# A change to a kernel

A Trainium2 kernel in raw Bass. Each change is traced through the code before it is run; then its result is given, and at the end why.

## The inputs

From the reference program:

~~~python
D_MODEL = 1024
BATCH = 1
SEQ = 2048
DEPTH = 2
DEC_BATCH = 8
DEC_SEQ = 4
PAST_LEN = 4096
PAGE_SIZE = 128
N_MIXERS = 2
N_A = (DEPTH + 1) // 2
N_B = DEPTH // 2
D_PLE = 256
EPS = 1e-6
D_RNN = D_MODEL
N_LRU_BLOCKS = 8
LRU_BLOCK = D_RNN // N_LRU_BLOCKS
CONV_W = 4
LRU_C = 8.0
HEAD_DIM = 64
N_HEADS = D_MODEL // HEAD_DIM
N_KV = N_HEADS // 4
GROUP = N_HEADS // N_KV
Q_W = N_HEADS * HEAD_DIM
KV_W = N_KV * HEAD_DIM
D_ATT = Q_W
WINDOW = 128
BLOCK = 128
ALIBI_MAX = 8.0
NEG_INF = -1e30
kernel_name = 'hybrid_rglru_swa_sink_decoder_step'
_drawn_inputs = setup_inputs
def setup_inputs(seed: int = 0) -> dict:
    key = jax.random.key(seed)
    ks = jax.random.split(key, 26)
    def nrm(k, shape, scale):
        return jax.random.normal(k, shape, jnp.float32) * scale
    a0 = jax.random.uniform(ks[20], (N_A, D_RNN), jnp.float32, 0.9, 0.999)
    s0 = a0 ** (1.0 / LRU_C)
    return {
        'x_prompt': nrm(ks[0], (BATCH, SEQ, D_MODEL), 1.0),
        'x_sample': nrm(ks[1], (DEC_BATCH, DEC_SEQ, D_MODEL), 1.0),
        'p_prompt': nrm(ks[2], (DEPTH, BATCH, SEQ, D_PLE), 1.0),
        'p_sample': nrm(ks[3], (DEPTH, DEC_BATCH, DEC_SEQ, D_PLE), 1.0),
        'state_lru_h': nrm(ks[4], (N_A, DEC_BATCH, D_RNN), 0.5),
        'state_conv': nrm(ks[5], (N_A, DEC_BATCH, CONV_W - 1, D_RNN), 1.0),
        'cache_k': nrm(ks[6], (N_B, DEC_BATCH, WINDOW, N_KV, HEAD_DIM), 1.0),
        'cache_v': nrm(ks[7], (N_B, DEC_BATCH, WINDOW, N_KV, HEAD_DIM), 1.0),
        'norm_g': 1.0 + nrm(ks[8], (DEPTH, D_MODEL), 0.02),
        'final_norm_g': 1.0 + nrm(ks[9], (D_MODEL,), 0.02),
        'ple_norm_g': 1.0 + nrm(ks[10], (DEPTH, D_MODEL), 0.02),
        'w_ple_gate': nrm(ks[11], (DEPTH, D_MODEL, D_MODEL), D_MODEL ** -0.5),
        'w_ple_proj': nrm(ks[12], (DEPTH, D_PLE, D_MODEL), D_PLE ** -0.5),
        'w_in_a': nrm(ks[13], (N_A, D_MODEL, 2 * D_RNN), D_MODEL ** -0.5),
        'conv_w_a': nrm(ks[14], (N_A, CONV_W, D_RNN), CONV_W ** -0.5),
        'conv_b_a': nrm(ks[15], (N_A, D_RNN), 0.01),
        'w_rgate': nrm(ks[16], (N_A, N_LRU_BLOCKS, LRU_BLOCK, LRU_BLOCK), LRU_BLOCK ** -0.5),
        'b_rgate': nrm(ks[17], (N_A, D_RNN), 0.01),
        'w_igate': nrm(ks[18], (N_A, N_LRU_BLOCKS, LRU_BLOCK, LRU_BLOCK), LRU_BLOCK ** -0.5),
        'b_igate': nrm(ks[19], (N_A, D_RNN), 0.01),
        'lru_lambda': jnp.log(s0) - jnp.log1p(-s0),
        'w_out_a': nrm(ks[21], (N_A, D_RNN, D_MODEL), D_RNN ** -0.5),
        'w_in_b': nrm(ks[22], (N_B, D_MODEL, Q_W + 2 * KV_W + D_ATT), D_MODEL ** -0.5),
        'sinks': nrm(ks[23], (N_B, N_HEADS), 0.5),
        'w_out_b': nrm(ks[24], (N_B, D_ATT, D_MODEL), D_ATT ** -0.5),
    }
def setup_inputs(seed=0):
    import zlib
    import numpy as np
    out = dict(_drawn_inputs(seed))
    spreads = {}
    factors = {'final_norm_g': 8.11, 'ple_norm_g': 29.313, 'b_rgate': 8.0, 'b_igate': 8.0, 'sinks': 7.054}
    for name, (base, spread) in spreads.items():
        noise = np.random.default_rng([zlib.crc32(name.encode()), seed]).standard_normal(out[name].shape)
        drawn = base * np.exp(spread * noise) if base else spread * noise
        out[name] = jnp.asarray(drawn.astype(out[name].dtype))
    for name, factor in factors.items():
        out[name] = (out[name] * factor).astype(out[name].dtype)
    return out
~~~

## The kernel

This version passes the check below. Parts that the changes do not touch are left out, as marked.

~~~python
from contextlib import ExitStack
import concourse.bass as bass
from concourse import mybir
F32 = mybir.dt.float32
F32R = mybir.dt.float32r
U32 = mybir.dt.uint32
ALU = mybir.AluOpType
ACT = mybir.ActivationFunctionType
AX_X = mybir.AxisListType.X
D = 1024
KT = D // 128
SEQ = 2048
# ... lines 13 to 26 left out
CHUNK_BLOCKS = (4, 3, 3, 3, 3)
CHUNKS = len(CHUNK_BLOCKS)
# ... lines 29 to 33 left out
assert BLK * sum(CHUNK_BLOCKS) == SEQ and T1 <= T0 <= 512 and NSEQ == 8 and ST == 4
# ... lines 35 to 50 left out
FLAT = max(flat_of(g) for g in range(CHUNKS))
# ... lines 52 to 54 left out
ORDER = [("X", 0), ("X", 1), ("X", 2)]
for _n in range(5):
    ORDER += [("G", _n), ("X", _n + 3)]
ORDER += [("G", 5), ("G", 6), ("G", 7)]
O0 = len(ORDER)
ORDER += [("O", m) for m in range(KT)]
Z0 = len(ORDER)
for _m in range(KT):
    ORDER += [("Z", _m), ("P", _m)]
L1 = len(ORDER)
ORDER += [("k", 0), ("k", 1), ("v", 0), ("v", 1)]
Q1 = len(ORDER)
ORDER += [("q", m) for m in range(KT)]
G1 = len(ORDER)
ORDER += [("g", m) for m in range(KT)]
O1 = len(ORDER)
ORDER += [("o", m) for m in range(KT)]
Z1 = len(ORDER)
for _m in range(KT):
    ORDER += [("z", _m), ("p", _m)]
NBLK = len(ORDER)
AT = {b: c for c, b in enumerate(ORDER)}
RING, STAGE = 4, 2
O_WIDE = 3
# ... lines 79 to 85 stand in the diff
    return pairs[:1] + ["samples"] + pairs[1:] if g == SAMPLES else pairs
PRE = [int(g > 0) for g in range(CHUNKS)]
TANH_LAG = [1 + int(g == SAMPLES) for g in range(CHUNKS)]
def filled_in(g, j):
    return j - PRE[g]
def value_step(g, t):
    last_pair = (CHUNK_BLOCKS[g] * (t // 2 + 1) - 1) // 2
    return max(entries_of(g).index(last_pair) + 2, filled_in(g, t) + TANH_LAG[g] + 1)
def tiles_in(g, i):
    return [t for t in range(KT) if value_step(g, t) == i]
def last_step(g):
    return value_step(g, KT - 1)
for _g in range(CHUNKS):
    assert units_of(_g) % 2 == 0
    for _j in range(3, KT):
        assert value_step(_g, _j - 3) <= filled_in(_g, _j) + TANH_LAG[_g]
EARLY_SCORES = {4: 0, 5: 1}
RI_BEFORE = {2: 0, 3: 1}
RI_BEFORE.update({2 * n: n for n in range(2, KT)})
# ... lines 105 to 109 left out
BANK, BEFORE = {}, {}
_held, _turn = {}, 0
for _g in range(CHUNKS):
    _turn = 1
    for _c, (_kind, _m) in enumerate(ORDER):
        if _kind in "Pp":
            BANK[_g, _c] = 6 + _m % 2
        elif _kind == "g":
            BANK[_g, _c], _turn = BANK_GATE, 2
        else:
            BANK[_g, _c] = _turn % RING_BANKS
            _turn += 1
        BEFORE[_g, _c] = _held.get(BANK[_g, _c])
        _held[BANK[_g, _c]] = (_g, _c)
BANK_MS, BANK_FIN, BANK_O = 3, 6, 3
BANK_BUSY, BANK_SPREAD = 5, (3, 4)
def score_bank(u):
# ... lines 127 to 132 stand in the diff
    return max(same[0 if is_small(j) else STAGE - 1], j - 2 * STAGE)
def norms_to(g, n):
    return 5 * g + n + int(g == 0 and n == 0)
def head_at(tile, par):
    return 4 * (2 * (tile // 4) + par) + tile % 4
def slope(head):
    return 2.0 ** (-8.0 * (head + 1) / NH)
V_G0, V_G1, V_P0, V_P1, V_FIN = 0, 8, 16, 24, 32
V_CW, V_CB, V_BR, V_BI, V_LAM, V_SINK, V_SINKS = 40, 72, 80, 88, 96, 104, 120
NVEC = V_SINKS + 2 * SG
N_IN0, N_FIN, N_PL0, N_IN1, N_PL1 = range(5)
class Stage:
    def __init__(self, nc, ctx, name, per=0, head=0, step=1):
        self.sem = ctx.enter_context(nc.semaphore(name))
        self.head, self.step = head, step
        per = per if isinstance(per, list) else [per] * CHUNKS
        self.past = [sum(per[:g]) for g in range(CHUNKS + 1)]
    def at(self, g, n):
        value = (self.head + self.past[g] + n) * self.step
        assert value > 0
        return value
def build(nc, A):
    ctx = ExitStack()
    with ctx:
        base = 16512
        place = [base]
        def sb_at(name, shape, dt, offset):
            return nc.alloc_sbuf_tensor_at(name, [128] + list(shape), dt, offset=offset)
        def sb(name, shape, dt=F32):
# ... lines 162 to 164 left out
            off = place[0]
            place[0] += (n + 31) // 32 * 32
            return sb_at(name, shape, dt, off)
        H = sb("resid", [KT * T0])
        a_at = place[0]
# ... lines 170 to 175 left out
        p_at = place[0]
# ... lines 177 to 179 left out
        assert 4 * NSEQ * NKV * HD <= 16 * T0
        W = sb("w_split", [RING, 2, KT, 128], F32R)
        ws_at = place[0]
        WS = sb("w_stage", [STAGE, KT, 128])
        WSS = sb("w_stage_small", [2, 128])
        KS = sb_at("ks", [2, NSEQ, SW], F32, ws_at)
        assert 8 * NSEQ * SW <= place[0] - ws_at
# ... lines 187 to 190 left out
        t_at = place[0]
# ... lines 192 to 197 left out
        TR2, AA2, TH2, TI2 = (sb_at(name, [FLAT], F32, p_at + 4 * FLAT * i)
                              for i, name in enumerate(("gate_r2", "decay2", "decay_th2", "gate_i2")))
        assert 16 * FLAT <= 16 * T0
# ... lines 201 to 203 left out
        assert 64 * (BLK + 1) <= 8256 and 8256 + 4 * max(CHUNK_BLOCKS) * NKV * HD <= 12352
        assert 12352 + 16 * (SKEYS + 1) <= place[0] - t_at
# ... lines 206 to 209 left out
        assert 16384 <= place[0] - t_at and 16 * T0 <= place[0] - t_at
# ... lines 211 to 214 left out
        sq_at = place[0]
# ... lines 216 to 219 left out
        assert 64 * BLK <= place[0] - sq_at
# ... lines 221 to 234 left out
        assert KT * T1 + 512 + KT * STOK <= KT * T0
# ... lines 236 to 248 left out
        assert LASTB * BLK == tokens_of(CHUNKS - 1)
        assert place[0] <= nc.sbuf_usable_end, place[0]
        WCB = nc.dram_tensor("w_cache", [NBLK - 2 * KT, 128, 2, KT, 128], F32, kind="Internal").ap()
        WCS = nc.dram_tensor("w_cache_small", [2 * KT, 128, 2, 2, 128], F32, kind="Internal").ap()
        PSUM = ctx.enter_context(nc.psum_tensor("psum", [128, 8, 512], F32))
        def bank(g, c):
            return PSUM[:, BANK[g, c], 0:tokens_of(g)]
        def resid(g):
            return H[:, 0:KT * tokens_of(g)].rearrange("p (k t) -> p k t", k=KT)
        def p_stage(g):
            return PS_[:, 0:2 * tokens_of(g)].rearrange("p (k t) -> p k t", k=2)
        def two(ap):
            return ap.rearrange("p (a s) -> p a s", a=2)
        def state_at(g):
            return prompt_of(g) + PAD
        def samples(ap):
            return ap.rearrange("p (s t) -> p s t", t=ST)
        def segments(ap):
            return ap.rearrange("p (s w) -> p s w", w=SEG)
        def staged(j):
# ... lines 269 to 276 stand in the diff
            return [t[:, 0:flat_of(g)] for t in ((TR2, AA2, TH2, TI2) if n % 2 else (TR, AA, TH, TI))]
        def stage(name, per=0, head=0, step=1):
            return Stage(nc, ctx, name, per, head, step)
        in_groups = [int(seqs_of(g) > 0) for g in range(CHUNKS)]
        after_first = [int(g > 0) for g in range(CHUNKS)]
        units = [units_of(g) for g in range(CHUNKS)]
        events = [units_of(g) + in_groups[g] for g in range(CHUNKS)]
        consts_in = stage("consts_in", step=16)
        memset_done = stage("memset_done")
        dve_setup = stage("dve_setup")
        act_setup = stage("act_setup")
        w_in = [stage(f"w_in{i}", step=16) for i in range(STAGE)]
# ... lines 289 to 296 stand in the diff
                for i in range(2)]
        h_in = stage("h_in", [pieces_of(g) * f for g, f in enumerate(after_first)], step=16)
        vec_in = stage("vec_in", step=16)
        first_in = [stage(f"first_in{i}", step=16) for i in range(X_PARTS)]
        state_in = stage("state_in", [2 * f for f in in_groups], step=16)
        state_out = stage("state_out", [2 * f for f in in_groups], step=16)
        p_in = stage("p_in", [2 * pieces_of(g) for g in range(CHUNKS)], step=16)
        masked = stage("masked", after_first)
        bias_in = stage("bias_in", step=16)
        q_clear = stage("q_clear", in_groups)
        ks_in = stage("ks_in", [2 * f for f in in_groups], step=16)
        kv_out = stage("kv_out", [(2 + NSEQ) * f for f in in_groups], step=16)
        k_out = stage("k_out", step=16)
        y_out = stage("y_out", [pieces_of(g) for g in range(CHUNKS)], step=16)
        end_out = stage("end_out", step=16)
        ops = ("in0", "y0", "pl0", "in1", "y1", "pl1")
        hi = {o: stage(o + "_hi", KT) for o in ops}
        lo = {o: stage(o + "_lo", KT) for o in ops}
# ... lines 315 to 346 left out
        p_ready = stage("p_ready", events)
        t_done = stage("t_done", events)
        pt_ready = stage("pt_ready", events)
        pt_old = stage("pt_old", units)
        sink_set = stage("sink_set", units)
        v_step = stage("v_step", 1)
        pairs = [units_of(g) // 2 for g in range(CHUNKS)]
        o_done = stage("o_done", [pairs[g] + in_groups[g] for g in range(CHUNKS)])
        o_read = stage("o_read", pairs)
        silu_done = stage("silu_done", 2 * KT)
        os_read = stage("os_read", in_groups)
        carry_done = stage("carry_done", 1)
        dve_chain = stage("dve_chain")
        act_chain = stage("act_chain")
        SAMPLE_EVENT = 2
        def event(g, u):
            return u + int(in_groups[g] and u >= SAMPLE_EVENT)
# ... lines 364 to 379 stand in the diff
                if is_small(c):
                    sp.dma_start(WSS[:], A["w_small"][SIZE_INDEX[c]]).then_inc(w_small_in.sem, 16)
                else:
                    s = SIZE_INDEX[c] % STAGE
                    sp.dma_start(WS[:, s, :, :], A["w_big"][SIZE_INDEX[c]]).then_inc(w_in[s].sem, 16)
# ... lines 385 to 391 stand in the diff
                return ap[:, :, TP:TP + STOK]
            def load_tokens(g, dst, src, sem):
                tp = prompt_of(g)
                sp.dma_start(dst[:, :, 0:tp], prompt_in(src, g)).then_inc(sem, 16)
                if seqs_of(g):
                    sp.dma_start(dst[:, :, tp:tokens_of(g)], samples_in(src, g)).then_inc(sem, 16)
            def store_tokens(g, dst, src, sem):
                tp = prompt_of(g)
                sp.dma_start(prompt_in(dst, g), src[:, :, 0:tp]).then_inc(sem, 16)
                if seqs_of(g):
                    sp.dma_start(samples_in(dst, g), src[:, :, tp:tokens_of(g)]).then_inc(sem, 16)
            def load_x(g, k):
                if k >= 2:
                    sp.wait_ge(lo["in0"].sem, lo["in0"].at(g, k - 1))
                load_tokens(g, XS[:, k % 2:k % 2 + 1, :], x[:, k:k + 1, :], x_in[k % 2].sem)
            def load_states(g):
                sp.dma_start(CST[:], A["conv_state"][0]).then_inc(state_in.sem, 16)
                sp.dma_start(HST[:], A["h_state"][0]).then_inc(state_in.sem, 16)
            def load_bias(i, quad):
                rows, sinks = A["bias_s"], A["vec"]
                to, at = slice(32 * i + 8 * quad, 32 * i + 8 * quad + 8), slice(32 * quad, 32 * quad + 8)
                if i == 0 and quad == 0:
                    sp.wait_ge(masked.sem, masked.at(0, 1))
                sp.dma_start(TBS[to], rows[at, :, 0:WIN]).then_inc(bias_in.sem, 16)
                sp.dma_start(SNK[to], sinks[at, V_SINKS:V_SINKS + 2 * SG]
                             .rearrange("p (a s) -> p a s", a=2)[:, :, 0:2]).then_inc(bias_in.sem, 16)
                for grp in range(2):
                    n = ST * (4 * grp + i)
                    sp.dma_start(TBN[to, :, grp, n:n + ST], rows[at, :, WIN:SW]).then_inc(bias_in.sem, 16)
# ... lines 421 to 439 stand in the diff
                        if LATE <= c < NBLK - 1:
                            keep_weights(c + 1)
                    if c == 11 and g:
                        sp.wait_ge(y_fin.sem, y_fin.at(g - 1, KT))
                        store_tokens(g - 1, y, resid(g - 1), y_out.sem)
                    if c == 14 and g:
                        sp.wait_ge(y_out.sem, y_out.at(g - 1, pieces_of(g - 1)))
                        load_tokens(g, resid(g), x, h_in.sem)
                    if c == O0 + 4:
                        sp.wait_ge(proj_done.sem, proj_done.at(g, O0 + 1))
                        load_tokens(g, p_stage(g), p0, p_in.sem)
                        if seqs_of(g):
                            sp.dma_start(A["h_state_out"][0], HSO[:]).then_inc(state_out.sem, 16)
                            sp.dma_start(A["conv_state_out"][0], CSO[:]).then_inc(state_out.sem, 16)
                    if c == L1 + 3 and seqs_of(g):
                        sp.wait_ge(proj_done.sem, proj_done.at(g, L1))
                        sp.dma_start(KS[:, :, :, 0:WIN], A["k_cache"][0]).then_inc(ks_in.sem, 16)
                        sp.dma_start(VS[:], A["v_cache"][0]).then_inc(ks_in.sem, 16)
# ... lines 458 to 470 left out
                    if c == O1 + 4:
                        sp.wait_ge(proj_done.sem, proj_done.at(g, O1 + 1))
# ... lines 473 to 482 left out
            g = CHUNKS - 1
# ... lines 484 to 486 left out
            sp.dma_start(A["v_out"], V[:, 0, :]).then_inc(end_out.sem, 16)
            for k in range(LAST_GP, KT, 2):
                sp.wait_ge(y_fin.sem, y_fin.at(g, k + 2 - LAST_GP))
                store_tokens(g, y[:, k:k + 2, :], resid(g)[:, k:k + 2, :], end_out.sem)
            sp.wait_ge(y_fin_gp.sem, LAST_GP)
            store_tokens(g, y[:, 0:LAST_GP, :], resid(g)[:, 0:LAST_GP, :], end_out.sem)
            sp.wait_ge(end_out.sem, (3 + (1 + (KT - LAST_GP) // 2) * pieces_of(g)) * 16)
            sp.wait_ge(y_out.sem, y_out.at(g, 0))
            sp.wait_ge(state_out.sem, state_out.at(CHUNKS, 0))
            sp.wait_ge(kv_out.sem, kv_out.at(CHUNKS, 0))
            sp.wait_ge(k_out.sem, 16)
        @block.gpsimd
        def _(pool):
            def split_low(g, j):
                if g or j not in GPSIMD_LOWS:
                    return
                n = 2 if is_small(j) else KT
# ... lines 504 to 511 stand in the diff
                if k >= 2:
                    pool.wait_ge(added[o].sem, added[o].at(g, k - 1))
                nc.gpsimd.tensor_tensor(acc, acc, square_of(g, o, k), ALU.add).then_inc(added[o].sem, 1)
            def y_value(g, o, i, t):
                tp, tt = prompt_of(g), tokens_of(g)
                pool.wait_ge(silu_done.sem, silu_done.at(g, i + 1))
                if o == "y1":
                    nb = blocks_of(g)
                    pool.wait_ge(o_read.sem, o_read.at(g, (nb * (t // 2) + nb - 1) // 2 + 1))
                tg = TG[:, t % 3]
                ins = nc.gpsimd.tensor_tensor(tg[:, 0:tp], tg[:, 0:tp], LR[:, t % 4, 0:tp], ALU.mult)
                if seqs_of(g) and o == "y0":
                    ins = nc.gpsimd.tensor_tensor(samples(tg[:, tp:tt]), samples(tg[:, tp:tt]),
                                                  segments(LR[:, t % 4, state_at(g):flat_of(g)])[:, :, PREV:], ALU.mult)
                elif seqs_of(g):
                    ins = nc.gpsimd.tensor_tensor(tg[:, tp:tt], tg[:, tp:tt], OS[:, t, :], ALU.mult)
                ins.then_inc(y_val[o].sem, 1)
            def y_low(g, o, t, dst_lo, dst_hi):
                tt = tokens_of(g)
                pool.wait_ge(hi[o].sem, hi[o].at(g, t + 1))
                nc.gpsimd.tensor_tensor(dst_lo[:, t, 0:tt], TG[:, t % 3, 0:tt], dst_hi[:, t, 0:tt].bitcast(F32),
                                        ALU.subtract).then_inc(lo[o].sem, 1)
# ... lines 534 to 544 left out
            def attention(g):
                steps = entries_of(g)
                for i in range(last_step(g) + 1):
# ... lines 548 to 557 left out
                    if 0 < i + PRE[g] < KT:
                        split_low(g, G1 + i + PRE[g] + AHEAD)
# ... lines 560 to 564 left out
            for g in range(CHUNKS):
                last = g == CHUNKS - 1
                for c in range(NBLK):
                    kind, m = ORDER[c - 1] if c else ("-", 0)
                    if kind == "G":
                        y_value(g, "y0", m, m)
                        y_low(g, "y0", m, Blo, Bhi)
                        split_low(g, c + AHEAD)
                        continue
                    if kind == "g":
                        if m == 0:
                            attention(g)
                        if m == KT - 1:
                            split_low(g, c + AHEAD)
                        continue
                    sum_first = m and kind in "Oo" or kind in "Pp" or kind in "Zz" and m == KT - 1
                    if not sum_first:
                        split_low(g, c + AHEAD)
# ... lines 583 to 588 left out
                    if kind in "Zz" and m == KT - 1:
# ... lines 590 to 595 left out
                    if sum_first:
                        split_low(g, c + AHEAD)
                    if kind == "k":
                        kn = slice(BLK, BLK + prompt_of(g))
                        pool.wait_ge(k_hi.sem, k_hi.at(g, m + 1))
                        nc.gpsimd.tensor_tensor(Klo[:, m, kn], K[:, m, 0:prompt_of(g)], Khi[:, m, kn].bitcast(F32),
                                                ALU.subtract).then_inc(k_lo.sem, 1)
# ... lines 603 to 605 left out
                    if kind == "q" and m == 2:
# ... lines 607 to 611 left out
                        if g == CHUNKS - 1:
# ... lines 613 to 615 left out
                        nc.gpsimd.tensor_tensor(VD[:, 0:nb, :], V[:, 0:nb, :], V[:, 1:nb + 1, :],
                                                ALU.subtract).then_inc(v_step.sem, 1)
                    if kind == "q":
                        tp = prompt_of(g)
                        pool.wait_ge(q_hi.sem, q_hi.at(g, m + 1))
                        nc.gpsimd.tensor_tensor(Alo[:, m, 0:tp], Q[:, m, 0:tp], Ahi[:, m, 0:tp].bitcast(F32),
                                                ALU.subtract).then_inc(q_lo.sem, 1)
                if not last:
                    add_square(g, "fin", KT - 1)
            g, t = CHUNKS - 1, tokens_of(CHUNKS - 1)
            pool.wait_ge(y_scaled.sem, LAST_GP)
            pool.wait_ge(spread_copied.sem, 1)
            for k in range(LAST_GP):
                nc.gpsimd.tensor_tensor(resid(g)[:, k, :], resid(g)[:, k, :], R[:, 0:t],
                                        ALU.mult).then_inc(y_fin_gp.sem, 1)
        @block.scalar
        def _(act):
            chain = [0]
            def link(ins):
                chain[0] += 1
                ins.then_inc(act_chain.sem, 1)
                act.wait_ge(act_chain.sem, chain[0])
            def split_high(g, j):
                if g or j >= NBLK:
                    return
                k = SIZE_INDEX[j]
                if is_small(j):
# ... lines 643 to 653 stand in the diff
                    act.wait_ge(added[o].sem, added[o].at(g, k - 2))
                nc.scalar.activation(acc if k == 0 else square_of(g, o, k), src, ACT.Square).then_inc(squared[o].sem, 1)
            def scaled_high(g, o, k, dst, src, col):
                nc.scalar.activation(dst[:, k, 0:tokens_of(g)], src, ACT.Copy,
                                     scale=VEC[:, col:col + 1]).then_inc(hi[o].sem, 1)
            def x_tile(g, k):
                if g == 0:
                    act.wait_ge(first_in[k // 2].sem, 16)
                    src = resid(0)[:, k, :]
                else:
                    act.wait_ge(x_in[k % 2].sem, x_in[k % 2].at(g, pieces_of(g) * (k // 2 + 1)))
                    src = XS[:, k % 2, 0:tokens_of(g)]
                square(g, "in0", k, src)
                scaled_high(g, "in0", k, Ahi, src, V_G0 + k)
            def root(g, n, dst):
                act.wait_ge(ms_done.sem, norms_to(g, n))
                t = tokens_of(g - 1 if n == N_FIN else g)
                nc.scalar.activation(dst[:, 0:t], PSUM[:, BANK_FIN if n == N_FIN else BANK_MS, 0:t], ACT.Sqrt,
                                     scale=1.0 / D, bias=EPT[:, 0:1]).then_inc(root_done.sem, 1)
            def gate_tanh(g, c, o=None):
                t, tt = ORDER[c][1], tokens_of(g)
# ... lines 675 to 677 left out
                nc.scalar.activation(TG[:, t % 3 if o else t % 2, 0:tt], GH[:, t % 2, 0:tt],
# ... lines 679 to 698 left out
            def y_high(g, o, t, dst):
                tt = tokens_of(g)
                act.wait_ge(y_val[o].sem, y_val[o].at(g, t + 1))
                nc.scalar.activation(dst[:, t, 0:tt], TG[:, t % 3, 0:tt], ACT.Copy).then_inc(hi[o].sem, 1)
# ... lines 703 to 710 left out
            def o_tiles(g, p):
# ... lines 712 to 715 left out
                if q0 == q1:
                    ins = nc.scalar.activation(LR[:, s0:s0 + 2, b0 * BLK:(b0 + 2) * BLK]
                                               .rearrange("p j (u q) -> p u j q", u=2),
                                               PSUM[:, BANK_O, :].rearrange("p (u j q) -> p u j q", u=2, j=2), ACT.Copy)
                else:
                    nc.scalar.activation(LR[:, s0:s0 + 2, b0 * BLK:(b0 + 1) * BLK],
                                         PSUM[:, BANK_O, 0:2 * BLK].rearrange("p (j q) -> p j q", j=2), ACT.Copy)
                    ins = nc.scalar.activation(LR[:, s1:s1 + 2, b1 * BLK:(b1 + 1) * BLK],
                                               PSUM[:, BANK_O, 2 * BLK:].rearrange("p (j q) -> p j q", j=2), ACT.Copy)
                ins.then_inc(o_read.sem, 1)
            def turned(g, i, e):
                if e == "samples":
                    act.wait_ge(t_done.sem, t_done.at(g, SAMPLE_EVENT + 1))
                    act.wait_ge(o_done.sem, o_done.at(g, i))
                    nc.scalar.activation(PT[:, 0, 0, :], PSUM[:, 6, :], ACT.Copy)
                    nc.scalar.activation(PT[0:STOK, 0, 1, :], PSUM[0:STOK, 7, :], ACT.Copy).then_inc(pt_ready.sem, 1)
                    return
                for u in (2 * e, 2 * e + 1):
# ... lines 734 to 736 left out
                    nc.scalar.activation(PT[:, u % 2, 0, :], PSUM[:, 6 + u % 2, :], ACT.Copy).then_inc(pt_ready.sem, 1)
            def attention(g):
                steps = entries_of(g)
                n = len(steps)
                for i in range(last_step(g) + 1):
                    j = i + PRE[g]
                    if i == 0 and j:
                        split_high(g, G1 + AHEAD)
                    if j < KT:
                        split_high(g, G1 + j + AHEAD)
# ... lines 747 to 775 left out
            for g in range(CHUNKS):
                last, tp, hg = g == CHUNKS - 1, prompt_of(g), resid(g)
                for c in range(NBLK):
                    kind, m = ORDER[c]
# ... lines 780 to 789 left out
                    if c and ORDER[c - 1][0] == "G":
                        y_high(g, "y0", ORDER[c - 1][1], Bhi)
                    split_high(g, c + AHEAD)
                    if kind == "G":
                        gate_tanh(g, c, "y0")
                    if kind in "Oo":
# ... lines 796 to 799 left out
                        if m == 6:
# ... lines 801 to 804 left out
                            nc.scalar.activation(Phi[:, :, 0:tokens_of(g)], p_stage(g), ACT.Copy).then_inc(p_hi.sem, 1)
                    if c in (Z0, L1, Z1):
                        root(g, {Z0: N_PL0, L1: N_IN1, Z1: N_PL1}[c], R)
                    if kind in "Zz":
# ... lines 809 to 823 left out
                    if kind == "p" and last and 3 <= m < 3 + LAST_GP:
                        k = m - 3
                        nc.scalar.activation(hg[:, k, :], hg[:, k, :], ACT.Copy,
                                             scale=VEC[:, V_FIN + k:V_FIN + k + 1]).then_inc(y_scaled.sem, 1)
                    if kind == "k":
                        act.wait_ge(proj_free.sem, proj_free.at(g, c + 1))
                        nc.scalar.activation(Khi[:, m, BLK:BLK + tp], K[:, m, 0:tp], ACT.Copy).then_inc(k_hi.sem, 1)
                    if kind == "q":
                        act.wait_ge(proj_free.sem, proj_free.at(g, c + 1))
                        nc.scalar.activation(Ahi[:, m, 0:tp], Q[:, m, 0:tp], ACT.Copy).then_inc(q_hi.sem, 1)
                        if m in EARLY_SCORES:
                            unit_exps(g, EARLY_SCORES[m])
                    if c in (Q1 + 1, Q1 + 2):
                        t, nb = c - Q1 - 1, blocks_of(g)
                        act.wait_ge(v_turned.sem, v_turned.at(g, t + 1))
                        ins = nc.scalar.activation(V[:, 1:1 + nb, t * 128:(t + 1) * 128],
                                                   PSUM[:, 6 + t, 0:tp].rearrange("p (b f) -> p b f", f=128), ACT.Copy)
                        if seqs_of(g):
                            ins = nc.scalar.activation(VN[0:STOK, t * 128:(t + 1) * 128],
                                                       PSUM[0:STOK, 6 + t, tp:tp + 128], ACT.Copy)
# ... lines 844 to 846 left out
            act.wait_ge(ms_done.sem, norms_to(CHUNKS, 0))
            act.wait_ge(p_lo.sem, p_lo.at(CHUNKS, 0))
            nc.scalar.activation(RT[:], PSUM[:, BANK_FIN, 0:LASTB], ACT.Sqrt, scale=1.0 / D,
                                 bias=EPT[:, 0:1]).then_inc(root_done.sem, 1)
            t = tokens_of(CHUNKS - 1)
            act.wait_ge(spread.sem, 2)
            nc.scalar.activation(R[:, 0:t], PSUM[:, BANK_SPREAD[1], 0:t], ACT.Copy).then_inc(spread_copied.sem, 1)
        @block.vector
        def _(dve):
            v = nc.vector
            chain = [0]
            def link(ins):
                chain[0] += 1
                ins.then_inc(dve_chain.sem, 1)
                dve.wait_ge(dve_chain.sem, chain[0])
            def product(g, c):
                dve.wait_ge(proj_done.sem, proj_done.at(g, c + 1))
            def low(g, o, k, dst_lo, dst_hi, src, col):
                tt = tokens_of(g)
                dve.wait_ge(hi[o].sem, hi[o].at(g, k + 1))
                v.scalar_tensor_tensor(dst_lo[:, k, 0:tt], src, VEC[:, col:col + 1], dst_hi[:, k, 0:tt].bitcast(F32),
                                       ALU.mult, ALU.subtract).then_inc(lo[o].sem, 1)
            def inverse(g, n, dst):
                t = tokens_of(g - 1 if n == N_FIN else g)
                dve.wait_ge(root_done.sem, norms_to(g, n))
                link(v.reciprocal(dst[:, 0:t], dst[:, 0:t]))
            def split_low(j):
                n = 2 if is_small(j) else KT
# ... lines 875 to 881 stand in the diff
                xb = XB[:, n % 2, 0:fl + PREV]
                product(g, c)
                seg = segments(xb[:, state_at(g) + PREV:]) if seqs_of(g) else None
                if n == 0:
                    if seqs_of(g):
                        dve.wait_ge(state_in.sem, state_in.at(g, 2))
                    inverse(g, N_IN0, RN)
                if seqs_of(g):
                    v.tensor_copy(seg[:, :, 0:PREV], CST[:, n])
                v.tensor_copy(xb[:, 0:PREV], CC[:, n])
                ins = v.tensor_tensor(xb[:, PREV:PREV + tp], bank(g, c)[:, 0:tp], RN[:, 0:tp], ALU.mult)
                if seqs_of(g):
                    ins = v.tensor_tensor(seg[:, :, PREV:], samples(bank(g, c)[:, tp:tt]), samples(RN[:, tp:tt]), ALU.mult)
                ins.then_inc(proj_free.sem, 1)
                dve.wait_ge(proj_free.sem, proj_free.at(g, c + 1))
                xc = XC[:, n % 2, 0:fl]
                link(v.tensor_scalar(xc, xb[:, 0:fl], VEC[:, V_CW + n:V_CW + n + 1],
                                     VEC[:, V_CB + n:V_CB + n + 1], ALU.mult, ALU.add))
# ... lines 900 to 933 left out
            def half_gate(g, c, slot, r):
                tt = tokens_of(g)
                product(g, c)
                v.scalar_tensor_tensor(GH[:, slot, 0:tt], bank(g, c), 0.5, r[:, 0:tt], ALU.mult,
                                       ALU.mult).then_inc(proj_free.sem, 1)
            def silu(g, i):
                tt = tokens_of(g)
# ... lines 941 to 943 left out
                tg = TG[:, i % KT % 3, 0:tt]
                v.scalar_tensor_tensor(tg, tg, 1.0, GH[:, i % 2, 0:tt], ALU.add, ALU.mult)\
                 .then_inc(silu_done.sem, 1)
            def embed(g, c, i, m, o):
                s, tt, h = m % 2, tokens_of(g), resid(g)[:, m, :]
                dve.wait_ge(tanh_done.sem, tanh_done.at(g, i + 1))
                product(g, c + 1)
                v.scalar_tensor_tensor(GH[:, s, 0:tt], TG[:, s, 0:tt], 1.0, bank(g, c + 1), ALU.add,
                                       ALU.mult).then_inc(proj_free.sem, 1)
                dve.wait_ge(proj_free.sem, proj_free.at(g, c + 2))
                v.scalar_tensor_tensor(h, GH[:, s, 0:tt], 0.5, h, ALU.mult, ALU.add)\
# ... lines 955 to 1005 left out
            def attention(g):
# ... lines 1007 to 1010 left out
                for i in range(last_step(g) + 1):
# ... lines 1012 to 1030 left out
                    if g == 0 and i < KT and G1 + i + AHEAD not in GPSIMD_LOWS:
                        split_low(G1 + i + AHEAD)
# ... lines 1033 to 1074 left out
            for g in range(CHUNKS):
                last, tp, tt, hg = g == CHUNKS - 1, prompt_of(g), tokens_of(g), resid(g)
# ... lines 1077 to 1079 left out
                for c in range(NBLK):
                    kind, m = ORDER[c]
# ... lines 1082 to 1085 left out
                    if c and ORDER[c - 1][0] == "G":
                        silu(g, ORDER[c - 1][1])
# ... lines 1088 to 1102 left out
                    if g == 0 and c + AHEAD < NBLK and c + AHEAD not in GPSIMD_LOWS:
                        split_low(c + AHEAD)
                    if kind in "Oo":
# ... lines 1106 to 1109 left out
                        v.tensor_tensor(hg[:, m, :], bank(g, c), hg[:, m, :], ALU.add)\
# ... lines 1111 to 1113 left out
                        if m == KT - 1:
# ... lines 1115 to 1117 left out
                            v.tensor_tensor(Plo[:, :, 0:tt], p_stage(g), Phi[:, :, 0:tt].bitcast(F32),
                                            ALU.subtract).then_inc(p_lo.sem, 1)
                    if kind in "Zz":
# ... lines 1121 to 1133 left out
                    if kind == "k":
# ... lines 1135 to 1139 left out
                        ins = v.tensor_tensor(K[:, m, 0:tp], bank(g, c)[:, 0:tp], R[:, 0:tp], ALU.mult)
                        if seqs_of(g):
                            ins = v.tensor_tensor(KS[:, m, :, WIN:], samples(bank(g, c)[:, tp:tt]), samples(R[:, tp:tt]),
                                                  ALU.mult)
                        ins.then_inc(proj_free.sem, 1)
                    if kind == "v":
                        product(g, c)
                        v.tensor_tensor(VT[:, m, 0:tt], bank(g, c), R[:, 0:tt], ALU.mult).then_inc(proj_free.sem, 1)
                    if kind == "q":
                        product(g, c)
                        v.scalar_tensor_tensor(Q[:, m, 0:tt], bank(g, c), HD ** -0.5, R[:, 0:tt],
# ... lines 1151 to 1155 left out
                        if m == KT - 1 and seqs_of(g):
                            dve.wait_ge(proj_free.sem, proj_free.at(g, c + 1))
                            dve.wait_ge(q_clear.sem, q_clear.at(g, 1))
                            for kp in range(2):
                                ins = v.tensor_copy(
                                    QS[:, kp, :, 16 * kp:16 * kp + 16].rearrange("p s (m t) -> p s m t", t=ST),
                                    Q[:, 4 * kp:4 * kp + 4, tp:tt].rearrange("p m (s t) -> p s m t", t=ST))
# ... lines 1163 to 1169 left out
                        attention(g)
            g, t = CHUNKS - 1, tokens_of(CHUNKS - 1)
            h = resid(g)[:, KT - 1, :]
            dve.wait_ge(h_new["fin"].sem, h_new["fin"].at(g, KT))
            v.tensor_tensor(GH[:, 0, 0:t], h, h, ALU.mult).then_inc(last_square.sem, 1)
            dve.wait_ge(root_done.sem, norms_to(CHUNKS, 0))
            link(v.reciprocal(RT[:], RT[:]))
            for b in range(LASTB):
                v.scalar_tensor_tensor(DIAG[:, b, :], IDN[:], RT[:, b:b + 1], IDN[:], ALU.mult,
                                       ALU.mult).then_inc(diag_done.sem, 1)
            dve.wait_ge(spread.sem, 1)
            for k in range(LAST_GP, KT):
                final(g, k, PSUM[:, BANK_SPREAD[0], 0:t])
        @block.tensor
        def _(pe):
            def project(g, c, hi_t, lo_t, ready, k0=0, k1=None):
                nk, tt = 2 if is_small(c) else KT, tokens_of(g)
# ... lines 1187 to 1204 stand in the diff
            def mean_square(g, o, acc, n):
                tt = tokens_of(g)
                pe.wait_ge(added[o].sem, added[o].at(g, KT - 1))
                if n != N_IN0:
                    pe.wait_ge(root_done.sem, norms_to(g, n) - 1)
                nc.tensor.matmul(PSUM[:, BANK_MS, 0:tt], ONE[:], acc[:, 0:tt], start=True,
                                 stop=True).then_inc(ms_done.sem, 1)
            def final_sum(g):
                tt = tokens_of(g)
                pe.wait_ge(added["fin"].sem, added["fin"].at(g, KT - 1))
                pe.wait_ge(proj_free.sem, proj_free.at(g, NBLK))
                nc.tensor.matmul(PSUM[:, BANK_FIN, 0:tt], ONE[:], ACC[:, 0:tt], start=True,
                                 stop=True).then_inc(ms_done.sem, 1)
            def keep_busy(n):
                for _ in range(n):
                    nc.tensor.matmul(PSUM[:, BANK_BUSY, 0:tokens_of(CHUNKS - 1)], ONE[:], ACC[:, 0:tokens_of(CHUNKS - 1)],
                                     start=True, stop=True)
            def last_sum(g):
                pe.wait_ge(added["fin"].sem, added["fin"].at(g, KT - 2))
                pe.wait_ge(proj_free.sem, proj_free.at(g, NBLK - 2))
# ... lines 1225 to 1262 left out
            def unit_scores(g, u):
# ... lines 1264 to 1271 left out
                for j in range(2):
                    for par in range(2):
                        h0 = 64 * par
                        for n, (q, keys) in enumerate(((Ahi, Khi), (Ahi, Klo), (Alo, Khi))):
# ... lines 1276 to 1289 left out
            def pair_values(g, p):
# ... lines 1291 to 1298 left out
                for u in (2 * p, 2 * p + 1):
                    quad, b = divmod(u, blocks_of(g))
                    for par in range(2):
                        kv = 2 * (quad // 2) + par
                        for h, vals in enumerate((V[:, b + 1], VD[:, b])):
# ... lines 1304 to 1350 left out
            def attention(g):
# ... lines 1352 to 1354 left out
                for i, e in enumerate(steps):
# ... lines 1356 to 1380 left out
            nc.tensor.matmul(PSUM[:, 0, 0:128], ONE[:], ONE[:], start=True, stop=True).then_inc(proj_done.sem, 1)
            for g in range(CHUNKS):
                for c in range(NBLK):
                    kind, m = ORDER[c]
# ... lines 1385 to 1416 left out
                    elif kind in "Pp":
# ... lines 1418 to 1444 left out
            last_sum(CHUNKS - 1)
def kernel(**inputs):
# ... lines 1447 to 1466 left out
    big = np.stack([w_block(take[k][0], take[k][1] + m) for k, m in ORDER if k not in "Pp"])
    small = np.stack([w_block(take[k][0], m) for k in "Pp" for m in range(KT)])
# ... lines 1469 to 1516 left out
    aps = {k: nc.dram_tensor(k, v.shape, F32, kind="ExternalInput").ap() for k, v in arrays.items()}
    aps.update({k: nc.dram_tensor(k, v, F32, kind="ExternalOutput").ap() for k, v in outs.items()})
# ... lines 1519 to 1533 left out
~~~

## The check

Each version is built for the chip and then run in the instruction-level simulator with its race detector on. The run must end, and the outputs must be finite and agree with the reference within bounds. A version can fail by a data race, a semaphore race, a deadlock, NaN or inf, wrong values, a read of memory that it has not written, or a refusal by the build. The simulator fills memory that was never written with NaN and refuses most reads of bytes that still belong to an earlier tile.

## Change 1, to the kernel above

~~~diff
--- before.py
+++ after.py
@@ -79,7 +79,7 @@
 AHEAD = RING - 1
 GPSIMD_LOWS = range(G1 + AHEAD, G1 + AHEAD + 6)
 LATE = NBLK - 8
-assert NBLK % RING == 0 and (NBLK - 2 * KT) % STAGE == 0
+assert (NBLK - 2 * KT) % STAGE == 0
 X_PARTS = 4
 def entries_of(g):
     pairs = list(range(units_of(g) // 2))
@@ -127,6 +127,31 @@
     return 4 if u % 2 == 0 else 6 if u == 1 else 1
 def is_small(c):
     return ORDER[c % NBLK][0] in "Pp"
+SLOT, FIRST_ROW, PRIOR = [], [], []
+_slots, _rows = list(range(RING)), {}
+for _turn in range(2):
+    SLOT, FIRST_ROW, PRIOR = [], [], []
+    for _c, (_kind, _m) in enumerate(ORDER):
+        if _kind in "Pp":
+            if _m == 0:
+                _small = _slots.pop(0)
+            _s, _r = _small, [2 * (_m % (KT // 2)), 2 * (_m % (KT // 2)) + 1]
+        else:
+            if _kind in "Zz" and _m == 0:
+                _slots = _slots[1:2] + _slots[0:1] + _slots[2:]
+            _s, _r = _slots.pop(0), list(range(KT))
+            _slots.append(_s)
+        SLOT.append(_s)
+        FIRST_ROW.append(_r[0])
+        PRIOR.append(sorted({_rows[_s, r] for r in _r if (_s, r) in _rows}))
+        _rows.update({(_s, r): _c - NBLK * (1 - _turn) for r in _r})
+        if _kind in "Pp" and _m == KT - 1:
+            _slots.append(_small)
+    assert _slots == list(range(RING))
+QUEUE = [RING + FIRST_ROW[c] // 2 if is_small(c) else SLOT[c] for c in range(NBLK)]
+QUEUES = RING + KT // 2
+PLACE_IN_QUEUE = [QUEUE[:c + 1].count(QUEUE[c]) for c in range(NBLK)]
+RELEASED_BY = {c: [j for j in range(2 * NBLK) if PRIOR[j % NBLK][-1] + NBLK * (j // NBLK) == c] for c in range(NBLK)}
 SIZE_INDEX = [sum(is_small(p) == is_small(c) for p in range(c)) for c in range(NBLK)]
 def before_in_stage(j):
     same = [p for p in range(j - 1, j - NBLK - 1, -1) if is_small(p) == is_small(j)]
@@ -269,8 +294,8 @@
             return WSS[:] if is_small(j) else WS[:, SIZE_INDEX[j % NBLK] % STAGE, :, :]
         def cached(c):
             if is_small(c):
-                return WCS[SIZE_INDEX[c]], W[:, c % RING, :, 0:2, :].bitcast(F32)
-            return WCB[SIZE_INDEX[c]], W[:, c % RING].bitcast(F32)
+                return WCS[SIZE_INDEX[c]], W[:, SLOT[c], :, FIRST_ROW[c]:FIRST_ROW[c] + 2, :].bitcast(F32)
+            return WCB[SIZE_INDEX[c]], W[:, SLOT[c]].bitcast(F32)
         def square_of(g, o, k):
             return LR[:, k % 2, 0:tokens_of(g)] if o == "in0" else SQ[:, k % 2, 0:tokens_of(g)]
         def gate_buffers(g, n):
@@ -289,8 +314,8 @@
         w_small_in = stage("w_small_in", step=16)
         w_hi = stage("w_hi_done")
         w_lo = stage("w_lo_done")
-        w_kept = [stage(f"w_kept{i}", step=16) for i in range(RING)]
-        w_back = [stage(f"w_back{i}", [NBLK // RING * f for f in after_first], step=16) for i in range(RING)]
+        w_kept = [stage(f"w_kept{i}", step=16) for i in range(QUEUES)]
+        w_back = [stage(f"w_back{i}", [QUEUE.count(i) * f for f in after_first], step=16) for i in range(QUEUES)]
         proj_done = stage("proj_done", NBLK, head=1)
         proj_free = stage("proj_free", NBLK)
         x_in = [stage(f"x_in{i}", [KT // 2 * pieces_of(g) * f for g, f in enumerate(after_first)], step=16)
@@ -364,16 +389,20 @@
         block = ctx.enter_context(nc.Block())
         @block.sync
         def _(sp):
-            def load_weights(g, j):
+            def reload_weights(g, j):
                 g, c = g + j // NBLK, j % NBLK
-                if g == CHUNKS:
+                if g in (0, CHUNKS):
                     return
-                if g:
-                    kept, place = cached(c)
-                    if g == 1 and c < RING:
-                        sp.wait_ge(w_kept[c].sem, w_kept[c].at(0, NBLK // RING))
-                    sp.wait_ge(proj_done.sem, proj_done.at(g, c - RING + 1))
-                    sp.dma_start(place, kept).then_inc(w_back[c % RING].sem, 16)
+                kept, place = cached(c)
+                if g == 1:
+                    for p in PRIOR[c]:
+                        if p < 0:
+                            q = QUEUE[p + NBLK]
+                            sp.wait_ge(w_kept[q].sem, w_kept[q].at(0, PLACE_IN_QUEUE[p + NBLK]))
+                sp.wait_ge(proj_done.sem, proj_done.at(g, PRIOR[c][-1] + 1))
+                sp.dma_start(place, kept).then_inc(w_back[QUEUE[c]].sem, 16)
+            def load_weights(c):
+                if c >= NBLK:
                     return
                 if c >= STAGE:
                     sp.wait_ge(w_lo.sem, w_lo.at(0, before_in_stage(c) + 1))
@@ -385,7 +414,7 @@
             def keep_weights(c):
                 kept, place = cached(c)
                 sp.wait_ge(w_lo.sem, w_lo.at(0, c + 1))
-                sp.dma_start(kept, place).then_inc(w_kept[c % RING].sem, 16)
+                sp.dma_start(kept, place).then_inc(w_kept[QUEUE[c]].sem, 16)
             def prompt_in(ap, g):
                 return ap[:, :, prompt_at(g):prompt_at(g) + prompt_of(g)]
             def samples_in(ap, g):
@@ -421,19 +450,26 @@
             x, y, p0, p1 = A["x"][0], A["y_out"][1], A["p0"][0], A["p1"][0]
             first = resid(0)
             sp.dma_start(VEC[:], A["vec"]).then_inc(vec_in.sem, 16)
-            load_weights(0, 0)
+            load_weights(0)
             for i in range(X_PARTS):
                 sp.dma_start(first[:, 2 * i:2 * i + 2, :], prompt_in(x[:, 2 * i:2 * i + 2, :], 0)).then_inc(first_in[i].sem, 16)
-            load_weights(0, 1)
+            load_weights(1)
             for dst, src in ((DIST[:], A["dist"]),
                              (IDN[:], A["ident"]), (WRI[:], A["w_ri"])):
                 sp.dma_start(dst, src).then_inc(consts_in.sem, 16)
             for j in range(STAGE, AHEAD):
-                load_weights(0, j)
+                load_weights(j)
             for g in range(CHUNKS):
                 last = g == CHUNKS - 1
                 for c in range(NBLK):
-                    load_weights(g, c + AHEAD)
+                    if g == 0:
+                        load_weights(c + AHEAD)
+                    if c == 0 and g:
+                        for j in RELEASED_BY[NBLK - 1]:
+                            reload_weights(g - 1, j)
+                    for b in range(NBLK - AHEAD) if g == 0 and c == NBLK - AHEAD else [c - 1] if c > (g == 0) * (NBLK - AHEAD) else []:
+                        for j in RELEASED_BY[b]:
+                            reload_weights(g, j)
                     if g == 0:
                         if c <= LATE:
                             keep_weights(c)
@@ -504,8 +540,8 @@
                 if j == GPSIMD_LOWS[0]:
                     pool.wait_ge(w_lo.sem, w_lo.at(0, j))
                 pool.wait_ge(w_hi.sem, w_hi.at(0, j + 1))
-                nc.gpsimd.tensor_tensor(W[:, j % RING, 1, 0:n, :], staged(j),
-                                        W[:, j % RING, 0, 0:n, :].bitcast(F32), ALU.subtract).then_inc(w_lo.sem, 1)
+                nc.gpsimd.tensor_tensor(W[:, SLOT[j], 1, FIRST_ROW[j]:FIRST_ROW[j] + n, :], staged(j),
+                                        W[:, SLOT[j], 0, FIRST_ROW[j]:FIRST_ROW[j] + n, :].bitcast(F32), ALU.subtract).then_inc(w_lo.sem, 1)
             def add_square(g, o, k):
                 acc = (ACCN if o == "in0" else ACC)[:, 0:tokens_of(g)]
                 pool.wait_ge(squared[o].sem, squared[o].at(g, k + 1))
@@ -643,11 +679,12 @@
                     act.wait_ge(w_small_in.sem, w_small_in.at(0, k + 1))
                 else:
                     act.wait_ge(w_in[k % STAGE].sem, w_in[k % STAGE].at(0, k // STAGE + 1))
-                if j >= RING:
-                    act.wait_ge(proj_done.sem, proj_done.at(0, j - RING + 1))
-                    act.wait_ge(w_kept[j % RING].sem, w_kept[j % RING].at(0, j // RING))
+                if PRIOR[j][-1] >= 0:
+                    act.wait_ge(proj_done.sem, proj_done.at(0, PRIOR[j][-1] + 1))
+                    for p in PRIOR[j]:
+                        act.wait_ge(w_kept[QUEUE[p]].sem, w_kept[QUEUE[p]].at(0, PLACE_IN_QUEUE[p]))
                 n = 2 if is_small(j) else KT
-                nc.scalar.activation(W[:, j % RING, 0, 0:n, :], staged(j), ACT.Copy).then_inc(w_hi.sem, 1)
+                nc.scalar.activation(W[:, SLOT[j], 0, FIRST_ROW[j]:FIRST_ROW[j] + n, :], staged(j), ACT.Copy).then_inc(w_hi.sem, 1)
             def square(g, o, k, src):
                 acc = (ACCN if o == "in0" else ACC)[:, 0:tokens_of(g)]
                 if k > 2:
@@ -875,7 +912,7 @@
                 if j == GPSIMD_LOWS[-1] + 1:
                     dve.wait_ge(w_lo.sem, w_lo.at(0, j))
                 dve.wait_ge(w_hi.sem, w_hi.at(0, j + 1))
-                v.tensor_tensor(W[:, j % RING, 1, 0:n, :], staged(j), W[:, j % RING, 0, 0:n, :].bitcast(F32),
+                v.tensor_tensor(W[:, SLOT[j], 1, FIRST_ROW[j]:FIRST_ROW[j] + n, :], staged(j), W[:, SLOT[j], 0, FIRST_ROW[j]:FIRST_ROW[j] + n, :].bitcast(F32),
                                 ALU.subtract).then_inc(w_lo.sem, 1)
             def conv(g, n):
                 c, tp, tt, fl = AT["X", n], prompt_of(g), tokens_of(g), flat_of(g)
@@ -1187,18 +1224,18 @@
                 k1 = nk if k1 is None else k1
                 if k0 == 0:
                     if g:
-                        pe.wait_ge(w_back[c % RING].sem, w_back[c % RING].at(g, c // RING + 1))
+                        pe.wait_ge(w_back[QUEUE[c]].sem, w_back[QUEUE[c]].at(g, PLACE_IN_QUEUE[c]))
                     else:
                         pe.wait_ge(w_lo.sem, w_lo.at(0, c + 1))
                     if BEFORE[g, c]:
                         before_g, before_c = BEFORE[g, c]
                         pe.wait_ge(proj_free.sem, proj_free.at(before_g, before_c + 1))
-                s = c % RING
+                s, r = SLOT[c], FIRST_ROW[c]
                 for k in range(k0, k1):
                     if ready is not None:
                         pe.wait_ge(ready.sem, ready.at(g, k + 1))
                     for n, (w, x) in enumerate(((0, hi_t), (0, lo_t), (1, hi_t))):
-                        ins = nc.tensor.matmul(bank(g, c), W[:, s, w, k, :], x[:, k, 0:tt],
+                        ins = nc.tensor.matmul(bank(g, c), W[:, s, w, r + k, :], x[:, k, 0:tt],
                                                start=(k == 0 and n == 0), stop=(k == nk - 1 and n == 2))
                 if k1 == nk:
                     ins.then_inc(proj_done.sem, 1)
~~~

### Trace

1. The diff by hunk:
- Line 79: the assert loses `NBLK % RING == 0`.
- Line 127: adds the tables `SLOT`, `FIRST_ROW`, `PRIOR`, `QUEUE`, `QUEUES`, `PLACE_IN_QUEUE`, `RELEASED_BY`.
- `cached`: W slot and rows come from the tables.
- `w_kept`, `w_back`: `QUEUES` semaphores each instead of `RING`.
- `reload_weights` is separated from `load_weights`; `keep_weights` increments by queue.
- SP loop: reloads are issued per released block.
- Pool, ScalarE and VectorE splits write `W[SLOT, half, FIRST_ROW...]`. ScalarE waits on `PRIOR`.
- `project`: reads row `r + k` and waits on `w_back[QUEUE[c]]`.

2. ORDER by number: X/G 0-15, O 16-23, Z/P 24-39 (Z even), k/v 40-43, q 44-51, g 52-59, o 60-67, z/p 68-83 (z even). NBLK = 84, with 68 big blocks and 16 small ones. 84 % 4 = 0 and 68 % 2 = 0, so both old asserts still hold.

3. Slots by hand.
- 0-23 use c % 4, and the list is [0,1,2,3] at 24. Z0 swaps it to [1,0,2,3], so 24 takes slot 1.
- P0 takes slot 0 as the small slot. Z1..Z7 (26,28,...,38) take 2,3,1,2,3,1,2. After 39 the list is [3,1,2,0].
- 40-67 cycle 3,1,2,0 seven times. z0 swaps to [1,3,2,0], so 68 takes 1 and the small slot is 3.
- z1..z7 take 2,0,1,2,0,1,2. Appending 3 gives [0,1,2,3], so the assert `_slots == list(range(RING))` holds in both turns.

4. Does a big block ever use the small slot while P blocks live there? Slot 0 is out of `_slots` from 25 to 39, and slot 3 from 69 to 83. Small rows are 0-1, 2-3, 4-5, 6-7, then repeat. `r + k` reaches at most 6 + 1 = 7, and big blocks use 0 + 7. All stay within KT = 8.

5. PRIOR, second turn (first-turn entries count as c - 84):
- 0: [-6], 1: [-4], 2: [-2], 3: [-7,-5,-3,-1]; 4-23: c - 4.
- 24: 21; 25,27,29,31: 20; 26: 22; 28: 23; 30: 24; 32: 26; 33: 25; 34: 28; 35: 27; 36: 30; 37: 29; 38: 32; 39: 31.
- 40: 34; 41: 36; 42: 38; 43: [33,35,37,39]; 44-67: c - 4.
- 68: 65; 69,71,73,75: 64; 70: 66; 72: 67; 74: 68; 76: 70; 77: 69; 78: 72; 79: 71; 80: 74; 81: 73; 82: 76; 83: 75.

Each list names the last users of exactly the rows to be overwritten.

6. Can ScalarE deadlock where the prior is closer than before? Only 24 (prior 21) and 68 (prior 65) are at distance 3. At c = 21, `split_high(24)` waits for projection 21 and keep 21.
- Projection 21 needs `w_lo` 22, which VectorE issues at c = 18 after ScalarE's split 21 of its own c = 18. It also needs the earlier holder of its bank, freed by VectorE's handling of an earlier block. The O activations were already required by block 16.
- Keep 21 is issued by SP at c = 21 after `load_weights(24)`. That load waits `w_lo` of block 22, because `same[1]` is 22, done at VectorE's c = 19.

Neither needs ScalarE past this point in the printed lines. At 65 the same holds: load 68 waits `w_lo` 66 (VectorE c = 63) and keep 65 follows. `RING_BANKS` and some PE lines around O blocks are left out. No printed line closes a cycle.

7. Are the ScalarE overwrites in chunk 0 ordered? `proj_done.at(0, PRIOR[j][-1] + 1)` covers TensorE's reads, since TensorE matmuls start and complete in program order, as the Trainium skill's TensorE page says. The loop over `PRIOR[j]` waits for each keep DMA by its own queue. For 43 that is queues 4,5,6,7 at places 2,2,2,2, from blocks 33,35,37,39. The low half is written after `w_hi`, so it follows the same waits. Blocks 0-3 have negative priors and fresh memory.

8. Can two keeps in flight share one semaphore? The DMA page warns that two such transfers let a partial count satisfy a wait. Queue 0 has 20 and then 43: split 25 waits keep 20 before ScalarE reaches split 43. Queue 4 has 25, 33, 69, 77: split 33 waits 25, split 43 waits 33, split 77 waits 69. Queue 3 ends at 64, awaited by 69. Each new keep follows completion of the previous one on its queue.

9. The SP reload schedule. Inverting `PRIOR` gives `RELEASED_BY`: 0->4, ..., 19->23, 20->[25,27,29,31], 21->24, 22->26, 23->28, 24->30, 25->33, 39->43, 64->[69,71,73,75], 65->68, 67->72, 76->82, 78->84, 80->85, 82->86, 83->87. Some entries such as 33, 77 and 79 are empty. Blocks 4-83 appear once each, and 84-87 are 0-3 of the next chunk.
- g = 0: at c = 81, b runs 0-80. All j < 84 return because g is 0; j = 84 and 85 issue (1,0) and (1,1). c = 82 (b = 81) has nothing. c = 83 (b = 82) issues (1,2).
- g = 1, c = 0: `RELEASED_BY[83]` with g - 1 issues (1,3). The general list is empty since c > 0 is false, so there is no duplicate.
- g = 1, c = 1: block 4. c = 22: block 24, waiting for projection 21. c = 79: (2,0). In g = 4, j >= 84 gives g = 5 and returns.

10. Do the first reloads wait for a keep that SP has not issued? (1,0) waits keep 78, issued at c = 77; (1,1) waits keep 80, issued at c = 79. Projection 80 was the old wait at c = 81 too, and loads 82 and 83 precede it. (1,2) waits keep 82, issued at c = 81. (1,3) waits keeps 77,79,81,83, the last issued at c = 82. No wait precedes its own trigger. Places: 78 is the 15th and last in queue 0 (6 + 7 + 2), and 80 and 82 are last in theirs, so these are full counts.

11. Is every DRAM copy complete before it is read back? Keeps up to 76 were awaited by ScalarE splits up to 83 (76 by 82, 75 by 83), and SP orders after those through `w_lo`. The remaining 77-83 are awaited directly in step 10 by (1,0) to (1,3), ahead of any reload of those blocks. The cache and place shapes match: 128 x 2 x 2 x 128 for small, 128 x 2 x 8 x 128 for big.

12. `w_back` and TensorE. `QUEUE.count(i) * f` per chunk agrees with `PLACE_IN_QUEUE` restarting each chunk; in queue 4 the places are 1,2,3,4. A reload goes out after `proj_done` of its prior, so the previous block on that queue had its `w_back` awaited. Block 69 (queue 4) follows projection 64, after 33. Block 3 of the next chunk (queue 3) follows projection 83, after 64. Two transfers on one semaphore do not overlap.

Is a reload ever issued too late? Block 43 needs projection 39, and 24 needs 21; SP's printed waits near them (`O0 + 4` waits projection 16, `L1 + 3` waits projection 40) lie behind PE. No cycle appears.

13. Operand legality: ScalarE, VectorE, Pool and PE still use SBUF W with unchanged partitions and free sizes; only offsets move, by whole 1024-byte row pairs. W does not grow. Semaphores grow by 8; the total cannot be formed from the printed lines, but the listed stages look under the 256 on the core, of which some are reserved.

14. Weighing. The riskiest access is the reload or split of 25, 27, 29 and 31 into slot 0, together with 43 over all eight small rows. These close on `PRIOR` 20 and on [33,35,37,39] with their four queue waits. The second risk is ScalarE's tighter wait at 24 and 68, closed by `w_lo` and keeps issued earlier. No race, wrong row or cycle was found; the forecast is a pass, with the left-out PE and bank lines as the remainder.

Verdict before the run: it passes the check (chance of passing: 90 in 100).

### Result

The version passed the check.

## Why change 1 passed

A near version deadlocked:

~~~text
DeadlockException: Deadlock detected!
simulate(): machine quiescent with 29 timeline(s) still parked — deadlock:
  core 0 I-139: parked on SemWait { wait: SyncWait { sync_type: semaphore, id: 108, ant_name: Some("w_lo_done"), wait_mode: sem_ge_imm, wait_value: Some(5), wait_reg: None }, receive_overhead_ns: 0 }
  core 0 I-2019: parked on SemWait { wait: SyncWait { sync_type: semaphore, id: 210, ant_name: Some("silu_done"), wait_mode: sem_ge_imm, wait_value: Some(1), wait_reg: None }, receive_overhead_ns: 35 }
[cut]
~~~

From that version to this one:

~~~diff
--- before.py
+++ after.py
@@ -471,4 +471,5 @@
                         for j in RELEASED_BY[b]:
                             reload_weights(g, j)
+                    if g == 0:
                         if c <= LATE:
                             keep_weights(c)
~~~

The change moves reloads into loops over released blocks, directly ahead of the chunk-0 keeps. In chunk 0 the `for b in ...` list is empty until `c == NBLK - AHEAD`, which is 81. A keep inside that loop would be skipped for every earlier block.

The line that prevents this is the second `if g == 0:`, at the level of the `for b` loop. With it, `if c <= LATE: keep_weights(c)` runs at c = 0, 1, 2 and so on. ScalarE's split of block 4 needs this: `PRIOR[4]` is [0], and it executes `act.wait_ge(w_kept[QUEUE[p]].sem, ...)`.

The near version lacks that line, so the keep falls inside `for b`. Keep 0 is never sent, ScalarE stops before writing block 4's high half, and its low half never follows. The message shows a wait for `w_lo_done` at 5, the count that includes block 4. Both `project` for block 4 and `load_weights(6)` wait for 5; the message does not say which I-139 is. The `silu_done` wait at 1 is likely downstream.

The deciding rule is in the code: a semaphore wait needs its increment issued. The rest holds by `PRIOR`, which gives each overwrite the last users of exactly its rows.

On a chip. No chip run of this version is shown, and a pass in the simulator leaves that open.

The trace in hindsight. The forecast was right. Steps 6 and 10 decided the liveness: they place keep 21 at c = 21, and keeps 78 and 80 at c = 77 and 79. Both take the keep's place in the loop as given. No step tests its nesting against the empty `for b` list, which is what the near version broke.

Step 12 is false in "`L1 + 3` waits projection 40": `proj_done.at(g, L1)` with `head=1` covers blocks 0 to 39, so it waits for block 39. The conclusion is unaffected.

Steps 6 and 12 rested partly on left-out PE and bank lines. The pass settles their doubt about a cycle in the simulator, and the unformed semaphore total of step 13 for the build.

To carry over. When a change puts new loops ahead of existing statements, check by indentation which loop each statement now belongs to, and on which trips that loop is empty. Then find the first wait that needs the statement's increment.
